# Transformer block with latent attention, retention and a gated convolutional FFN

A Trainium2 kernel in Tile, and a series of changes to it. Each change is traced through the code, then its result is given.

The kernel runs one block over 2048 tokens in 16 tiles of 128: a norm, latent attention and retention, their output projection, and a feed-forward part whose 22 hidden blocks pass through a short convolution and a gate. Operands are split into a high and a low float32r part, and `mm3` adds three TensorE products in PSUM. The feed-forward part runs per half of the tokens: `up` forms seven products per hidden block and stores the gated result in `g_s`, and `down` multiplies it by `w_down` in two passes `q`. While `down` works on half 0, `z1_early` begins to bring in the attention rows of half 1; `half_1_forms` finishes this afterwards and adds their projection. The rows are staged in `u`, `raws`, `ms`, `ys` and `fs`. The tile framework follows the accesses to each buffer in code order and sets the waits between engines and DMAs.

## The inputs

The reference program's inputs, by name, type and shape:

~~~text
x: float32 [1, 2048, 1024]
positions: int32 [1, 2048]
attn_norm_w: float32 [1, 1024]
w_in: float32 [1, 1024, 2464]
ret_gn_w: float32 [1, 512]
mla_q_norm_w: float32 [1, 256]
w_uq: float32 [1, 256, 768]
mla_kv_norm_w: float32 [1, 128]
w_ukv: float32 [1, 128, 1024]
w_out: float32 [1, 1024, 1024]
ffn_norm_w: float32 [1, 1024]
w_up: float32 [1, 1024, 5632]
conv_w: float32 [1, 3, 5632]
conv_b: float32 [1, 5632]
w_down: float32 [1, 2816, 1024]
final_norm_w: float32 [1024]
~~~

## The kernel

This version passes the check below. Parts that the changes do not touch are left out, as marked.

~~~python
import math
from contextlib import ExitStack
import numpy as np
import concourse.bacc as bacc
import concourse.bass as bass
import concourse.tile as tile
from concourse import mybir
from concourse.bass_utils import run_bass_kernel_spmd
F32 = mybir.dt.float32
F32R = mybir.dt.float32r
I32 = mybir.dt.int32
AF = mybir.ActivationFunctionType
ALU = mybir.AluOpType
AX = mybir.AxisListType.X
PSUM = bass.MemoryType.PSUM
DRAM = bass.MemoryType.DRAM
P = 128
D = 1024
S = 2048
NT = S // P
KC = D // P
HALF = S // 2
TH = HALF // P
H = 8
DFF = 2816
NFB = DFF // P
EPS = 1e-6
MLA_W = 416
ATT_SCALE = 96 ** -0.5
NEG = -1e30
MAGIC = 12582912.0
TWO_PI = 2.0 * math.pi
PI_C = (6.25, 0.03125, 0.00193023681640625, TWO_PI - 6.25 - 0.03125 - 0.00193023681640625)
PI_LO = 3.1415925
RSQRT_MAGIC = 1595932665.0
RSQRT_A, RSQRT_B = 0.703952253, 2.38924456
def f32(ap):
    return ap.bitcast(F32)
AHEAD = 2
RET_SHARE = .91
ATT_SHARE = .6
LEAD = 9
Z1_ORDER = (8, 12, 9, 13, 10, 14, 11, 15)
class Block:
    def __init__(self, ctx, tc, a):
        self.ctx, self.tc, self.nc, self.a = ctx, tc, tc.nc, a
    def split(self, hi, lo, src, hi_eng="act", lo_eng="pool"):
        nc = self.nc
        if hi_eng == "act":
            nc.scalar.activation(hi, src, AF.Copy)
        else:
            nc.vector.tensor_copy(hi, src)
        eng = nc.gpsimd if lo_eng == "pool" else nc.vector
        eng.tensor_tensor(lo, src, f32(hi), op=ALU.subtract)
    def mm3(self, out, lh, ll, rh, rl, start, stop):
        mm = self.nc.tensor.matmul
        mm(out, lhsT=lh, rhs=rh, start=start, stop=False)
        mm(out, lhsT=lh, rhs=rl, start=False, stop=False)
        mm(out, lhsT=ll, rhs=rh, start=False, stop=stop)
    def load_split(self, src, shape, w=None, lo_eng="pool", raw=None, prepare=None):
        n = math.prod(shape[1:])
        r = (self.raw.tile([P, D], F32, name="raw") if raw is None else raw)[:, :n]
        if w is None:
            w = self.ring.tile([P, 2, D], F32R, name="w")[:, :, :n]
# ... lines 65 to 72 left out
    def rstd(self, pool, ms, tag, mult=1.0, eps=None, more=None):
        nc = self.nc
        w = ms.shape[-1]
        m2 = 1.0 / (mult * mult)
        v = pool.tile([P, w], F32, name=f"v_{tag}")
        r = pool.tile([P, w], F32, name=f"r_{tag}")
        z = pool.tile([P, w], F32, name=f"z_{tag}")
        if more is not None:
            nc.vector.scalar_tensor_tensor(v, ms, EPS, more, op0=ALU.add, op1=ALU.add)
        elif eps is None:
            nc.vector.tensor_scalar(v, ms, m2, m2 * EPS, op0=ALU.mult, op1=ALU.add)
        else:
            nc.vector.scalar_tensor_tensor(v, ms, m2, eps, op0=ALU.mult, op1=ALU.add)
        nc.vector.tensor_scalar(r.bitcast(I32), v.bitcast(I32), -0.5, RSQRT_MAGIC, op0=ALU.mult, op1=ALU.add)
        nc.vector.tensor_tensor(z, r, r, op=ALU.mult)
        nc.vector.scalar_tensor_tensor(z, z, -0.375 * RSQRT_A, v, op0=ALU.mult, op1=ALU.mult)
        nc.vector.scalar_tensor_tensor(r, z, 0.375 * RSQRT_A * RSQRT_B, r, op0=ALU.add, op1=ALU.mult)
        nc.vector.tensor_tensor(z, r, r, op=ALU.mult)
        nc.vector.scalar_tensor_tensor(z, z, 64.0 / 9.0, v, op0=ALU.mult, op1=ALU.mult)
        nc.vector.scalar_tensor_tensor(z, z, -10.0 / 3.0, z, op0=ALU.add, op1=ALU.mult)
        nc.vector.scalar_tensor_tensor(r, z, 5.0, r, op0=ALU.add, op1=ALU.mult)
        return r
    def norm(self, xt, wb, dst=None):
        nc = self.nc
        sq = self.c1.tile([P, D], F32, name="hn")
        dst = sq if dst is None else dst
        ss = self.cs.tile([P, 1], F32, name="ss")
        nc.scalar.activation(sq, xt, AF.Square, scale=D ** -0.5, accum_out=ss)
        r = self.rstd(self.cs, ss, "n")
        nc.vector.scalar_tensor_tensor(dst, xt, r, wb, op0=ALU.mult, op1=ALU.mult)
        return dst
    def turn(self, hn, hi, lo, psum, pstag, half):
        nc = self.nc
        tp = psum.tile([P, 4, P], F32, name=pstag)
        for k in range(4):
            kc = 4 * half + k
            nc.tensor.transpose(tp[:, k, :], hn[:, kc * P:(kc + 1) * P], self.ident)
        sl = slice(4 * half, 4 * half + 4)
        self.split(hi[:, sl, :], lo[:, sl, :], tp, "act", "dve")
    def rope_angles(self, t0, tmp):
        nc = self.nc
        ang, k, r = (tmp.tile([P, 2, 4, 32], F32, name=n) for n in ("ang", "sk", "sr"))
# ... lines 115 to 127 left out
    def rope_tables(self, t0, r):
        nc, sl = self.nc, slice(t0, t0 + 4)
        nc.scalar.activation(self.cosT[:, sl], r[:, 1], AF.Sin)
        nc.scalar.activation(self.sgnT[:, sl, 32:64], r[:, 0], AF.Sin)
        nc.scalar.activation(self.sgnT[:, sl, 0:32], r[:, 0], AF.Sin, scale=-1.0)
    def rope_fm(self, tok, tf, tmp, psum):
        nc = self.nc
        w = tmp.tile([P, 2, P], F32, name="tw")
# ... lines 136 to 142 left out
        tp = psum.tile([P, 4, P], F32, name="tp")
# ... lines 144 to 148 left out
    def in_mm(self, out, h, W, part):
        wh, wl = W[part]
        for k in range(2):
            kc = 2 * part + k
            self.mm3(out, h[:, 0, kc, :], h[:, 1, kc, :], wh[:, k, :], wl[:, k, :], kc == 0, kc == KC - 1)
    def stage_1(self, early, late):
        nc, a, tc = self.nc, self.a, self.tc
        e1 = early.enter_context(tc.tile_pool(name="me1", bufs=1))
        e2 = early.enter_context(tc.tile_pool(name="me2", bufs=2))
        e3 = early.enter_context(tc.tile_pool(name="me3", bufs=3))
        c1 = late.enter_context(tc.tile_pool(name="m1", bufs=1, side="right"))
        c2 = late.enter_context(tc.tile_pool(name="m2", bufs=2, side="right"))
        c4 = late.enter_context(tc.tile_pool(name="m4", bufs=6, side="right"))
        ps_t = early.enter_context(tc.tile_pool(name="ps_t", bufs=4, space=PSUM))
        ps_m = late.enter_context(tc.tile_pool(name="ps_m", bufs=4, space=PSUM, side="right"))
        xts, hns, hts, lats, owed = {}, {}, {}, {}, []
        def load_x(pair):
            if 2 * pair < NT:
                x2 = self.ring.tile([P, 2, D], F32, name="w")
                nc.sync.dma_start(x2, a["x"][2 * pair * P:(2 * pair + 2) * P, :].rearrange("(t p) d -> p t d", p=P))
                xts[2 * pair], xts[2 * pair + 1] = x2[:, 0], x2[:, 1]
        def squares(tok, lt, ps):
            ss = e2.tile([P, 3], F32, name="ss")
            if tok < NT:
                hns[tok] = e2.tile([P, D], F32, name="hn")
                nc.scalar.activation(hns[tok], xts[tok], AF.Square, scale=D ** -0.5, accum_out=ss[:, 0:1])
            if ps is not None:
                lat = lats[lt] = e2.tile([P, 416], F32, name="lat")
# ... lines 177 to 191 left out
        def turned(tok, half):
            if tok < NT:
                if half == 0:
                    hts[tok] = e3.tile([P, 2, KC, P], F32R, name="hT")
                h = hts[tok]
                self.turn(hns[tok], h[:, 0], h[:, 1], ps_t, "tp", half)
                if half:
                    hns.pop(tok)
                    nc.sync.dma_start(f32(self.hT_s[tok]), f32(h))
        def latent(tok, ps, r):
# ... lines 202 to 205 left out
            k1 = e2.tile([P, 2, 16], F32, name="k1")
            k2 = e2.tile([P, 2, 16], F32, name="k2")
# ... lines 208 to 212 left out
        def latent_turned(tok, cT, kp):
            i = tok % 4
            lat = lats.pop(tok)
            tp = ps_t.tile([P, 4, P], F32, name="tp")
# ... lines 217 to 222 left out
        def rows_out(src, dsts, n, copied=False):
            f = src
            if not copied:
                f = c4.tile([P, 512], F32, name="f")
# ... lines 227 to 233 left out
        def q_rows(j, g, cT):
            ps = ps_m.tile([P, 512], F32, name="pm")
            cs = slice(j * P, (j + 1) * P)
            for r in range(2):
                self.mm3(ps, wn[0][:, r, cs], wn[1][:, r, cs], cT[:, 0, r, :], cT[:, 1, r, :], r == 0, r == 1)
            rows_out(ps, [self.q_s[2 * j + b, g, 0:64] for b in range(2)], 64)
        us, later, flip = {}, [], [False]
        def q_rot(j, sw, g, cT, tf):
            if sw == 0:
                us[j] = c1.tile([P, 2, 512], F32, name="u")
            u = us[j]
            ps = ps_m.tile([P, 512], F32, name="pm")
# ... lines 246 to 252 left out
        def k_rows(j, g, cT):
            ps = ps_m.tile([P, 512], F32, name="pm")
            cs = slice(j * P, (j + 1) * P)
            self.mm3(ps, wkv[0][:, 0, cs], wkv[1][:, 0, cs], cT[:, 0, 2, :], cT[:, 1, 2, :], True, True)
            rows_out(ps, [self.k_s[2 * j + b, g] for b in range(2)], 64)
        def v_rows(i, g, cT):
            tok = 4 * g + i
            sl = slice(i * P, (i + 1) * P)
            ps = ps_m.tile([P, 512], F32, name="pm")
            self.mm3(ps, cT[:, 0, 2, sl], cT[:, 1, 2, sl], wkv[0][:, 1], wkv[1][:, 1], True, True)
            rows_out(ps, [self.v_s[tok * P:(tok + 1) * P, :]], P)
        def unit():
            late = later[:]
            later.clear()
            if owed:
                f, args = owed.pop(0)
                f(*args)
            for f, args in late:
                f(*args)
        def owe(g, cT, kp, tf):
            nc.sync.dma_start(self.kpe_s[g], kp)
            for j in range(4):
                owed.extend([(q_rows, (j, g, cT)), (k_rows, (j, g, cT)),
                             (q_rot, (j // 2, j % 2, g, cT, tf)), (v_rows, (j, g, cT))])
            owed.append((lambda: None, ()))
        x2 = self.ring.tile([P, 2, D], F32, name="w")
# ... lines 279 to 282 left out
        wb = e1.tile([P, D], F32, name="anw")
        nc.sync.dma_start(wb, a["attn_norm_w"].broadcast_to([P, D]))
        squares(0, None, None)
        spare = self.ring.tile([P, 2, D], F32, name="w")
        W = [self.load_split(a["w_mla"][:, 2 * j:2 * j + 2, :], [P, 2, MLA_W], lo_eng=("pool", "dve")[j % 2],
# ... lines 288 to 294 left out
        lnw = e1.tile([P, 384], F32, name="lnw")
# ... lines 296 to 298 left out
        def turn_one():
            t, grp, rot = rots.pop(0)
            latent_turned(t, *grp[1:3])
            next(rot)
            if t % 4 == 3:
                owe(*grp)
        for tok in range(NT):
            g, i = divmod(tok, 4)
            if i == 0:
                done = group
                cT = c2.tile([P, 2, 3, 512], F32R, name="cT")
                kp = c2.tile([34, 512], F32, name="kp")
                tf = c2.tile([P, 2, 512], F32, name="tf")
# ... lines 312 to 314 left out
            last, ps = ps, ps_m.tile([P, 512], F32, name="pm")
# ... lines 316 to 318 left out
            for part in range(4):
# ... lines 320 to 340 left out
                if tok == 1:
# ... lines 342 to 345 left out
                    if part == 2:
                        wkv = self.load_split(a["w_ukv"], [P, 2, 512], c1.tile([P, 2, D], F32R, name="wkv"))
# ... lines 348 to 371 left out
    def ret_pools(self, ctx):
        tc = self.tc
        self.hp = ctx.enter_context(tc.tile_pool(name="rh", bufs=2))
        self.r1 = ctx.enter_context(tc.tile_pool(name="r1", bufs=1))
        self.r2 = ctx.enter_context(tc.tile_pool(name="r2", bufs=2))
        self.pr_m = ctx.enter_context(tc.tile_pool(name="pr_m", bufs=1, space=PSUM))
        self.pr_x = ctx.enter_context(tc.tile_pool(name="pr_x", bufs=2, space=PSUM))
    def att_pools(self, ctx):
        nc, a, tc = self.nc, self.a, self.tc
        self.kp = ctx.enter_context(tc.tile_pool(name="ak", bufs=5, side="right"))
        self.b1 = b1 = ctx.enter_context(tc.tile_pool(name="a1", bufs=1, side="right"))
        self.b2 = ctx.enter_context(tc.tile_pool(name="a2", bufs=2, side="right"))
        self.b3 = ctx.enter_context(tc.tile_pool(name="a3", bufs=3, side="right"))
        self.pa_m = ctx.enter_context(tc.tile_pool(name="pa_m", bufs=1, space=PSUM, side="right"))
        self.pa_s = ctx.enter_context(tc.tile_pool(name="pa_s", bufs=2, space=PSUM, side="right"))
        self.pa_o = ctx.enter_context(tc.tile_pool(name="pa_o", bufs=1, space=PSUM, side="right"))
        self.unit = b1.tile([P, P], F32R, name="unit")
        nc.scalar.activation(self.unit, self.ident, AF.Copy)
        m = b1.tile([P, 640], F32R, name="mqk")
        r = self.raw.tile([P, D], F32, name="raw")[:, :640]
# ... lines 392 to 394 left out
        self.ones = b1.tile([P, 2], F32R, name="ones")
        nc.vector.memset(f32(self.ones), 1.0)
        self.vts = [b1.tile([P, 4, 160], F32R, name=f"v{i}") for i in range(5)]
# ... lines 398 to 412 left out
    def centred(self, r):
        nc = self.nc
        v = r[:, :, 256:384].rearrange("p k (h d) -> p k h d", d=64)
        m = self.cv.tile([P, 2, 2], F32, name="wm")
        nc.vector.tensor_reduce(m, v, axis=AX, op=ALU.add)
        nc.vector.tensor_scalar(m, m, -1.0 / 64, None, op0=ALU.mult)
        nc.gpsimd.tensor_tensor(v, v, m.unsqueeze(3).broadcast_to([P, 2, 2, 64]), op=ALU.add)
    def ret_weights(self, p, j):
        w = self.load_split(self.a["w_ret"][p][:, 2 * j:2 * j + 2, :], [P, 2, 512], lo_eng="dve" if j % 2 else "pool", prepare=self.centred)
        self.Wr.setdefault(p, []).append(w)
    def out_weights(self, kcs):
        for kc in kcs:
            wh, wl = self.load_split(self.a["w_out"][kc * P:(kc + 1) * P, :], [P, D], lo_eng="pool" if kc % 2 else "dve")
            self.Wo[kc] = [(wh[:, dh * 512:(dh + 1) * 512], wl[:, dh * 512:(dh + 1) * 512]) for dh in range(2)]
    def out_weights_att(self, kc):
        r = self.u2.rearrange("p a b -> p (a b)")
        self.nc.sync.dma_start(r, self.a["w_out"][kc * P:(kc + 1) * P, :])
        self.Wo[kc] = []
        for w, dh in zip(self.slots(1), range(2)):
            self.split(w[:, 0:512], w[:, 512:], r[:, dh * 512:(dh + 1) * 512])
            self.Wo[kc].append((w[:, 0:512], w[:, 512:]))
    def next_weights(self, p):
        self.Wr.pop(p)
        if p < 2:
            for j in range(4):
                self.ret_weights(p + 2, j)
        else:
            self.out_weights(range(4, 8) if p == 2 else range(4))
    def ret_stream(self):
        nc, a = self.nc, self.a
        hs, pend = {}, None
        def load(ch):
            if ch < 8 and ch not in hs:
                t = hs[ch] = []
                for tt in range(2):
                    h = self.hp.tile([P, 2, KC, P], F32R, name="h")
                    nc.sync.dma_start(f32(h), f32(self.hT_s[2 * ch + tt]))
                    t.append(h)
# ... lines 451 to 496 left out
    def ret_chunk(self, p, ch, W, hs):
        nc, c1, c2, px = self.nc, self.r1, self.r2, self.pr_x
        mm = nc.tensor.matmul
        qk = c2.tile([P, 2, 4, 64], F32, name="qk")
        vg = c2.tile([P, 2, 256], F32, name="vg")
        V = c2.tile([P, 2, 2, 2, 64], F32R, name="V")
        sg = c2.tile([P, 2, P], F32, name="sg")
        for tt in range(2):
            tok = 2 * ch + tt
            ps = self.pr_m.tile([P, 512], F32, name="pm")
# ... lines 507 to 510 left out
            X = ps[:, 0:256].rearrange("p (h two d) -> p h two d", two=2, d=32)
            t1 = c1.tile([P, 4, 2, 32], F32, name="t1")
            t2 = c1.tile([P, 4, 2, 32], F32, name="t2")
# ... lines 514 to 521 left out
        S = c1.tile([P, 2, 4, 2, 64], F32R, name="S")
        self.split(S[:, :, :, 0, :], S[:, :, :, 1, :], qk, "act", "pool")
        th = c1.tile([P, 2, P], F32, name="th")
        nc.scalar.activation(th, vg[:, :, P:], AF.Tanh, scale=0.5)
        nc.vector.scalar_tensor_tensor(sg, th, 1.0, vg[:, :, P:], op0=ALU.add, op1=ALU.mult)
        vs = c1.tile([P, 2, 2, 64], F32, name="vs")
# ... lines 528 to 531 left out
        tq = px.tile([P, 2, 256], F32, name="x")
        tk = px.tile([P, 2, 256], F32, name="x")
# ... lines 534 to 539 left out
        Q = c1.tile([P, 2, 256], F32R, name="Q")
        K = c1.tile([P, 2, 256], F32R, name="K")
        Qs = c1.tile([P, 2, 256], F32R, name="Qs")
# ... lines 543 to 546 left out
        SC = c1.tile([P, 2, 2, 384], F32R, name="SC")
        for x in range(2):
            ps = px.tile([P, 512], F32, name="x")
# ... lines 550 to 557 left out
        R = self.R[p]
        if ch:
            G = c1.tile([P, 2, 64], F32, name="G")
            Rst = c1.tile([P, 2, 2, 64], F32R, name="Rst")
# ... lines 562 to 564 left out
        o = c2.tile([P, 4, 64], F32, name="o")
        for ib in range(2):
            ps = px.tile([P, 512], F32, name="x")
# ... lines 568 to 582 left out
        if ch < 7:
            pr = px.tile([P, 512], F32, name="x")
# ... lines 585 to 595 left out
        sq = c1.tile([P, 4, 64], F32, name="gsq")
        nc.scalar.activation(sq, o, AF.Square, scale=0.125)
        s2 = c2.tile([P, 4], F32, name="gs2")
# ... lines 599 to 603 left out
        tm = px.tile([P, 2, P], F32, name="x")
        for ib in range(2):
            nc.tensor.transpose(tm[:, ib, :], o[:, 2 * ib:2 * ib + 2, :], self.ident)
        m = c2.tile([P, 2, P], F32, name="m")
# ... lines 608 to 610 left out
    def att_chunk(self, h, c):
        if (h, c) not in self.kv:
            nc = self.nc
            r = self.raw.tile([P, D], F32, name="raw")
# ... lines 615 to 618 left out
            k = self.kp.tile([98, 2, 512], F32R, name="k")
# ... lines 620 to 624 left out
    def att_max(self, h, g):
        nc, b2 = self.nc, self.b2
        q = b2.tile([98, 2, 512], F32R, name="q")
        r = self.raw.tile([P, D], F32, name="raw")
        nc.sync.dma_start(r[0:96, 0:512], self.q_s[h, g])
        self.split(q[0:96, 0], q[0:96, 1], r[0:96, 0:512])
        mx = b2.tile([P, 4, 4], F32, name="mx")
        for i in range(4):
            for c in range(g + 1):
                k, _ = self.att_chunk(h, c)
                w = min(512, (4 * g + i + 1) * P - c * 512)
                N = max(w, 256)
                ps = self.pa_m.tile([P, 512], F32, name="sm")
# ... lines 638 to 643 left out
        nm = b2.tile([P, 4], F32, name="nm")
        nc.vector.tensor_reduce(nm, mx[:, :, :g + 1], axis=AX, op=ALU.max, negate=True)
        n2 = b2.tile([P, 4, 2], F32R, name="n2")
        self.split(n2[:, :, 0], n2[:, :, 1], nm, "dve", "dve")
        yield 1, q
        row = self.pa_m.tile([P, 512], F32, name="sm")
# ... lines 650 to 653 left out
    def att_group(self, h, g, q):
        nc, b2, b3 = self.nc, self.b2, self.b3
        mm = nc.tensor.matmul
        o2 = self.pa_o.tile([P, 512], F32, name="o2")
        o3 = self.pa_o.tile([P, 512], F32, name="o3")
        den = b2.tile([P, 512], F32, name="den")
        nkb = 4 * g + 4
        pcs = {}
        def score(kb):
# ... lines 663 to 666 left out
            ps = self.pa_s.tile([P, 512], F32, name="s")
# ... lines 668 to 673 left out
            pc = b3.tile([P, 2, 512], F32R, name="pc")
# ... lines 675 to 686 left out
        def value(kb):
            pc, vt, r0 = pcs.pop(kb)
            mm(o2[:, r0:], lhsT=vt[:, 0:P], rhs=pc[:, 0, r0:], start=kb == 0, stop=kb == nkb - 1)
            mm(o3[0:96, r0:], lhsT=vt[:, 64:160], rhs=pc[:, 1, r0:], start=kb == 0, stop=kb == nkb - 1)
        def finish():
            dps = self.pa_m.tile([P, 512], F32, name="sm")
# ... lines 693 to 698 left out
            if h == H - 1:
                flat = [d[g].rearrange("h i p -> (h i p)").rearrange("(a x) -> a x", x=32) for d in (self.den_s, self.denl_s, self.rden_s)]
                rc = b2.tile([P, 2, 32], F32, name="rc")
# ... lines 702 to 715 left out
        t = b2.tile([P, 512], F32, name="ot")
        nc.scalar.activation(t, o2, AF.Copy)
        tl = self.b1.tile([P, 512], F32, name="otl")
        nc.scalar.activation(tl[0:96], o3[0:96], AF.Copy)
        nc.gpsimd.tensor_tensor(t[0:64], t[0:64], tl[0:64], op=ALU.add)
        nc.sync.dma_start(self.denl_s[g, h].rearrange("i p -> (i p)").unsqueeze(0), tl[64:65])
        dn = b3.tile([P, 2, 512], F32R, name="pc")
        self.split(dn[:, 0], dn[:, 1], den, "act", "pool")
        rs = slice((h % 2) * 64, (h % 2) * 64 + 64)
        for j in range(2):
# ... lines 726 to 729 left out
    def out_pools(self, ctx):
        nc, a, tc = self.nc, self.a, self.tc
        self.mp = ctx.enter_context(tc.tile_pool(name="cm", bufs=3))
        self.c1 = ctx.enter_context(tc.tile_pool(name="c1", bufs=1))
        self.cs = ctx.enter_context(tc.tile_pool(name="cs", bufs=3))
        self.yp = ctx.enter_context(tc.tile_pool(name="cy", bufs=3))
        self.pu = ctx.enter_context(tc.tile_pool(name="pc_u", bufs=3, space=PSUM))
        self.mx = {}
        self.fnw = self.c1.tile([P, D], F32, name="rowwt")
        nc.sync.dma_start(self.fnw, a["ffn_norm_w"].broadcast_to([P, D]))
    def ret_load(self, t, r, m):
        self.nc.sync.dma_start(r, self.mix_s[t])
        self.split(m[:, 0], m[:, 1], r, "act", "pool")
    def heads_in(self, t, r, rd):
        nc = self.nc
        nc.sync.dma_start(r, self.mixa_s[t].rearrange("a p k x -> p a k x"))
        for j in range(2):
            src = self.rden_s[t // 4, :, t % 4, :].rearrange("(k two) x -> two k x", two=2)[j:j + 1]
            nc.sync.dma_start(rd[j * 64:(j + 1) * 64], src.broadcast_to([64, 4, P]))
    def heads_sum(self, r, rd):
        self.nc.gpsimd.tensor_tensor(r[:, 0], r[:, 0], r[:, 1], op=ALU.add)
        self.nc.gpsimd.tensor_tensor(r[:, 0], r[:, 0], rd, op=ALU.mult)
    def att_load(self, t, r, rd, m):
        self.heads_in(t, r, rd)
        self.heads_sum(r, rd)
        self.split(m[:, 0], m[:, 1], r[:, 0], "act", "pool")
    def out_load(self, t):
        mx = self.mx[t] = [self.mp.tile([P, 2, 4, P], F32R, name="m") for _ in range(2)]
        self.ret_load(t, self.raw.tile([P, 4, P], F32, name="raw"), mx[0])
        self.att_load(t, self.raw.tile([P, 2, 4, P], F32, name="raw"), self.mp.tile([P, 4, P], F32, name="rd", bufs=1), mx[1])
    def out_mm(self, pss, m, kc, start, stop):
        for dh in range(2):
            wh, wl = self.Wo[kc][dh]
            self.mm3(pss[dh], m[:, 0, kc % 4, :], m[:, 1, kc % 4, :], wh, wl, start, stop)
    def out_add(self, y, pss):
        for dh in range(2):
            ds_ = slice(dh * 512, (dh + 1) * 512)
            self.nc.vector.tensor_tensor(y[:, ds_], pss[dh], y[:, ds_], op=ALU.add)
    def out_tile(self, t):
        nc, mx = self.nc, self.mx.pop(t)
        y = self.yp.tile([P, D], F32, name="y")
        nc.sync.dma_start(y, self.a["x"][t * P:(t + 1) * P, :])
        pss = [self.pu.tile([P, 512], F32, name="u") for _ in range(2)]
        for kc in range(KC):
            self.out_mm(pss, mx[kc // 4], kc, kc == 0, kc == KC - 1)
            if kc < KC - 1:
                yield 1280
        self.out_add(y, pss)
        yield 1280
        hn = self.norm(y, self.fnw)
        self.owed = [(self.y_s[t], y), (self.hn_s[t], hn)]
    def out_stream(self):
        for t in range(TH):
            while (H - 1, t // 4) not in self.att_done:
                yield 0
# ... lines 785 to 793 left out
    def pay(self):
        for d, s in self.owed:
            self.nc.sync.dma_start(d, s)
        self.owed = []
    def ffn_pools(self, ctx):
        nc, a, tc = self.nc, self.a, self.tc
        fx = ctx.enter_context(tc.tile_pool(name="fx", bufs=1))
        self.cs = ctx.enter_context(tc.tile_pool(name="fs", bufs=1))
        self.pb = ctx.enter_context(tc.tile_pool(name="pb", bufs=8, space=PSUM))
        self.u = fx.tile([P, 2, 1026], F32, name="u")
        self.u2 = fx.tile([P, 2, 512], F32, name="u2")
        self.p1 = fx.tile([P, 512], F32, name="p1")
        self.cw = fx.tile([P, 2 * NFB, 4], F32, name="cw")
        self.tail = fx.tile([P, NFB, 2, 2], F32, name="tail")
        self.raws = [self.raw.tile([P, D], F32, name="raw") for _ in range(2)] + [fx.tile([P, D], F32, name=f"xr{i}") for i in range(2)]
        nc.sync.dma_start(self.cw, a["conv"])
    def slots(self, n, dtype=F32R):
        r = []
        for _ in range(n):
            w = self.ring.tile([P, 2, D], dtype, name="w")
            r += [w[:, 0], w[:, 1]]
        return r
    def aside_slots(self):
        if self.ms is None:
            self.ms = self.slots(1)
        self.ys, self.fs = self.slots(1, F32), self.slots(2, F32)
    def bank(self):
        return self.pb.tile([P, 512], F32, name="b")
    def slot_split(self, src, n, lo_eng="pool"):
        s = self.order[self.turn_ % len(self.order)]
        self.turn_ += 1
        self.split(s[:, 0:512], s[:, 512:], src, "act", lo_eng)
        return tuple(x.rearrange("p (k f) -> p k f", f=n) for x in (s[:, 0:512], s[:, 512:]))
    def token_forms(self, i, x0, x1):
        nc, F = self.nc, self.F
        b = []
        for x in (x0, x1):
            for half in range(2):
                t = self.bank()
                for k in range(4):
                    kc = 4 * half + k
                    nc.tensor.transpose(t[:, k * P:(k + 1) * P], x[:, kc * P:(kc + 1) * P], self.ident)
                b.append(t)
        b11, b21, b12, b22 = b
        t1, t2, t3, t4 = (self.u.rearrange("p a b -> p (a b)")[:, 4 + k * 512:4 + (k + 1) * 512] for k in range(4))
        sl = slice(i * P, (i + 1) * P)
        def put(n, src, lo_eng):
            self.split(F[:, n, 0, :, sl], F[:, n, 1, :, sl], src.rearrange("p (k x) -> p k x", k=4), "act", lo_eng)
        put(0, b11, "dve")
        nc.vector.tensor_copy(t4, b11)
        nc.scalar.activation(t3, b12, AF.Copy)
        nc.vector.tensor_tensor(t1, b12, t4, op=ALU.subtract)
        nc.vector.tensor_tensor(t2, b22, t1, op=ALU.subtract)
        put(1, t2, "pool")
        nc.vector.tensor_tensor(t3, b22, t3, op=ALU.subtract)
        put(6, t3, "pool")
        put(4, t1, "pool")
        nc.vector.tensor_tensor(t4, b21, t2, op=ALU.subtract)
        put(2, t4, "pool")
        put(3, b22, "dve")
        put(5, b21, "dve")
    def half_0_forms(self):
        nc, hn = self.nc, self.fs
        def rows(i):
            for j in range(2):
                nc.sync.dma_start(hn[2 * (i % 2) + j], self.hn_s[4 * j + i])
        def tile_out(t):
            m, y = self.ms[t % 2].rearrange("p (a k x) -> p a k x", a=2, k=4), self.ys[t % 2]
            pss = [self.bank() for _ in range(2)]
            for kc in range(4):
                self.out_mm(pss, m, kc, kc == 0, kc == 3)
            self.out_add(y, pss)
            nc.sync.dma_start(self.y_s[t], y)
            if t + 2 < NT:
                self.z0_load(t + 2)
        for t in (8, 9):
            self.z0_load(t)
        rows(0)
        rows(1)
        tile_out(8)
        for i in range(4):
            if i:
                tile_out(9 + 2 * i - 1)
            tile_out(9 + 2 * i) if i < 3 else None
            self.token_forms(i, hn[2 * (i % 2)], hn[2 * (i % 2) + 1])
            if i < 2:
                rows(i + 2)
            if i == 0:
                self.up_load(0)
        tile_out(15)
        self.up_start(0)
    def z0_load(self, t):
        m, r = self.ms[t % 2].rearrange("p (a k x) -> p a k x", a=2, k=4), self.raws[t % 2][:, 0:512].rearrange("p (k x) -> p k x", k=4)
        self.ret_load(t, r, m)
        self.nc.sync.dma_start(self.ys[t % 2], self.a["x"][t * P:(t + 1) * P, :])
    def heads_load(self, n):
        t = Z1_ORDER[n]
        self.hr = self.fs[n % 2].rearrange("p (a k x) -> p a k x", a=2, k=4)
        self.hd = self.fs[2 + n % 2].rearrange("p (a k x) -> p a k x", a=2, k=4)[:, 0]
        self.heads_in(t, self.hr, self.hd)
    def heads_store(self, n):
        self.heads_sum(self.hr, self.hd)
        self.nc.sync.dma_start(self.mixn_s[n], self.hr[:, 0])
    def z1_load(self, n):
        r = (self.raws[n % 2][:, 0:512] if n > 1 else self.u.rearrange("p a b -> p (a b)")[:, n * 512:(n + 1) * 512]).rearrange("p (k x) -> p k x", k=4)
        m = self.ms[n % 2].rearrange("p (a k x) -> p a k x", a=2, k=4)
        self.nc.sync.dma_start(r, self.mixn_s[n])
        self.split(m[:, 0], m[:, 1], r, "act", "pool")
    def z1_early(self, n):
        if n % 4 == 2 and n < 4 * TH:
            self.heads_load(n // 4)
        if n % 4 == 1 and 4 < n < 4 * TH + 4:
            self.heads_store(n // 4 - 1)
        if n == 2 * NFB - 3:
            self.nc.sync.dma_start(self.u2.rearrange("p a b -> p (a b)"), self.a["ffn_norm_w"].broadcast_to([P, D]))
            self.ms = self.slots(1)
        if n >= 2 * NFB - 2:
            self.z1_load(n - (2 * NFB - 2))
    def half_1_forms(self):
        nc, hn, fnw = self.nc, self.fs, self.u2.rearrange("p a b -> p (a b)")
        for n in range(2):
            nc.sync.dma_start(self.ys[n], self.y_s[Z1_ORDER[n]])
        self.up_load(0)
        self.pay()
        ss = {}
        def scaled(n):
            t = Z1_ORDER[n]
            r = self.rstd(self.cs, ss.pop(n), "n")
            nc.vector.scalar_tensor_tensor(hn[n % 4], self.ys[n % 2], r, fnw, op0=ALU.mult, op1=ALU.mult)
            nc.sync.dma_start(self.y_s[t], self.ys[n % 2])
            if n + 2 < TH:
                nc.sync.dma_start(self.ys[n % 2], self.y_s[Z1_ORDER[n + 2]])
        for n, t in enumerate(Z1_ORDER):
            m, y = self.ms[n % 2].rearrange("p (a k x) -> p a k x", a=2, k=4), self.ys[n % 2]
            pss = [self.bank() for _ in range(2)]
            for kc in range(4, 8):
                self.out_mm(pss, m, kc, kc == 4, kc == 7)
            if n + 2 < TH:
                self.z1_load(n + 2)
            if n:
                scaled(n - 1)
            self.out_add(y, pss)
            ss[n] = self.cs.tile([P, 1], F32, name=f"ss{n % 2}")
            nc.scalar.activation(hn[n % 4], y, AF.Square, scale=D ** -0.5, accum_out=ss[n])
            if n in (3, 5):
                self.token_forms(n // 2 - 1, hn[(n - 3) % 4], hn[(n - 2) % 4])
        self.up_start(1, 1)
        scaled(TH - 1)
        self.token_forms(2, hn[0], hn[1])
        for _ in range(3):
            next(self.prep)
        self.token_forms(3, hn[2], hn[3])
    def up_load(self, fb):
        if fb < NFB:
            for j in range(2):
                self.nc.sync.dma_start(self.raws[(2 * fb + j + 2) % 4], self.a["w_up"][j * NFB + fb].rearrange("p k f -> p (k f)"))
    def up_start(self, half, lead=None):
        self.order, self.turn_, self.prep = self.slots(6), 0, self.all_forms(half)
        for _ in range(LEAD if lead is None else lead):
            next(self.prep)
    def all_forms(self, half):
        yield from self.weight_forms()
        for _ in range(3):
            yield
        self.down_begin(half)
        for n in range(2):
            yield from self.down_prepare(n)
    def weight_forms(self):
        nc, a = self.nc, self.a
        t1, t2 = (self.fs[0][:, k * 512:(k + 1) * 512] for k in range(2))
        sub = lambda o, x, y: nc.gpsimd.tensor_tensor(o, x, y, op=ALU.subtract)
        W = self.W = {}
        def raw(fb, j, k):
            return self.raws[(2 * fb + j + 2) % 4][:, k * 512:(k + 1) * 512]
        def put(fb, n, src):
            W[fb, n] = self.slot_split(src, P)
        for fb in range(NFB):
            self.up_load(fb + 1)
            g0, g1, v0, v1 = (raw(fb, j, k) for j in range(2) for k in range(2))
            put(fb, 0, g0)
# ... lines 974 to 990 left out
    def up(self, half):
# ... lines 992 to 998 left out
        def product(fb, n):
            ps = self.bank()
            wh, wl = self.W.pop((fb, n))
            for kc in range(4):
                self.mm3(ps, wh[:, kc, :], wl[:, kc, :], F[:, n, 0, kc, :], F[:, n, 1, kc, :], kc == 0, kc == 3)
            next(prep, None)
            return ps
        def add(out, ps, x):
            nc.vector.tensor_tensor(out, ps, x, op=ALU.add)
        def conv(acc, fb, j):
            w0, w1, w2, b = (self.cw[:, j * NFB + fb, k:k + 1] for k in range(4))
            x = u[:, j]
            nc.scalar.activation(acc, x[:, 2:1026], AF.Identity, scale=w2, bias=b)
            nc.vector.scalar_tensor_tensor(acc, x[:, 1:1025], w1, acc, op0=ALU.mult, op1=ALU.add)
            nc.vector.scalar_tensor_tensor(acc, x[:, 0:1024], w0, acc, op0=ALU.mult, op1=ALU.add)
# ... lines 1014 to 1016 left out
        for fb in range(NFB):
            nc.scalar.activation(p1, product(fb, 0), AF.Copy)
            add(u2, product(fb, 1), p1)
            add(u3, product(fb, 6), u2)
            if owed:
# ... lines 1022 to 1028 left out
            if fb < NFB - 1:
                conv(av, fb, 1)
            add(u[:, 0, 514:], product(fb, 3), u2)
            add(u[:, 0, 2:514], product(fb, 5), p1)
            conv(ag, fb, 0)
            if fb == NFB - 1:
                conv(av, fb, 1)
            if half == 0:
                nc.vector.tensor_copy(self.tail[:, fb], u[:, :, 1024:])
            th = u[:, 0, 2:]
            nc.scalar.activation(th, ag, AF.Tanh, scale=0.5)
            nc.vector.scalar_tensor_tensor(ag, th, 1.0, ag, op0=ALU.add, op1=ALU.mult)
            nc.vector.scalar_tensor_tensor(ag, ag, 0.5, av, op0=ALU.mult, op1=ALU.mult)
            owed = (self.g_s[half, fb], ag)
        nc.sync.dma_start(*owed)
    def down_load(self, n):
        if n < 2 * NFB:
            q, fb = divmod(n, NFB)
            self.nc.sync.dma_start(self.raws[n % 2], self.a["w_down"][fb * P:(fb + 1) * P, :])
            self.nc.sync.dma_start(self.raws[2 + n % 2][:, 0:512], self.g_s[self.half, fb][:, q * 512:(q + 1) * 512])
    def down_begin(self, half):
        self.half, self.rows = half, {}
        self.turn_ = self.turn_ % len(self.order)
        self.down_load(0)
        self.down_load(1)
    def down_prepare(self, n):
        if n < 2 * NFB:
            if n == 2 * NFB - 6 and self.half == 0:
                self.order, self.turn_ = self.order[6:], 0
            w = self.raws[n % 2]
            r = self.rows[n] = [self.slot_split(self.raws[2 + n % 2][:, 0:512], P, "dve")]
            yield
            for dh in range(2):
                r.append(self.slot_split(w[:, dh * 512:(dh + 1) * 512], 512))
                yield
            self.down_load(n + 2)
    def down(self, half, ctx):
        nc, a = self.nc, self.a
        yp = ctx.enter_context(self.tc.tile_pool(name="dy", bufs=5, side="right"))
        d1 = ctx.enter_context(self.tc.tile_pool(name="d1", bufs=2, side="right"))
        onw = d1.tile([P, D], F32, name="rowwt", bufs=1)
        nc.sync.dma_start(onw, a["final_norm_w"].broadcast_to([P, D]))
        def finish(t, y, pss):
            for dh in range(2):
                ds_ = slice(dh * 512, (dh + 1) * 512)
                nc.vector.tensor_tensor(y[:, ds_], pss[dh], y[:, ds_], op=ALU.add)
        def close(t, y):
            ss = self.cs.tile([P, 2], F32, name="ss2")
            sq = d1.tile([P, 512], F32, name="sq")
            for dh in range(2):
                nc.scalar.activation(sq, y[:, dh * 512:(dh + 1) * 512], AF.Square, scale=D ** -0.5, accum_out=ss[:, dh:dh + 1])
            y0, y1 = y[:, 0:512], y[:, 512:]
            nc.gpsimd.tensor_tensor(y0, y0, onw[:, 0:512], op=ALU.mult)
            r = self.rstd(self.cs, ss[:, 0:1], "n", more=ss[:, 1:2])
            nc.scalar.activation(y0, y0, AF.Copy, scale=r)
            nc.vector.scalar_tensor_tensor(y1, y1, r, onw[:, 512:], op0=ALU.mult, op1=ALU.mult)
            self.owed.append((a["out"][t * P:(t + 1) * P, :], y))
        def block(n, t):
            q, fb = divmod(n, NFB)
            (gh, gl), *wd = self.rows[n]
            for dh in range(2):
                wh, wl = (x[:, 0, :] for x in wd[dh])
                self.mm3(banks[t][dh], gh[:, t, :], gl[:, t, :], wh, wl, fb == 0, fb == NFB - 1)
        def prepare(n):
            for _ in self.down_prepare(n):
                pass
        for _ in self.prep:
            pass
        for q in range(2):
            t0 = half * TH + q * 4
            banks = [[self.bank() for _ in range(2)] for _ in range(4)]
            last = 4 if half and q else 1
            for fb in range(NFB - last):
                n = q * NFB + fb
                if fb == 2:
                    self.pay()
                if fb == NFB - 5:
                    ys = []
                    for t in range(4):
                        ys.append(yp.tile([P, D], F32, name="y"))
                        nc.sync.dma_start(ys[t], self.y_s[t0 + t])
                for t in range(4):
                    block(n, t)
                prepare(n + 2)
                if half == 0:
                    if q and NFB - 6 <= fb < NFB - 2:
                        self.out_weights_att(fb - NFB + 10)
                    self.z1_early(n)
            for k in range(last - 2):
                prepare(2 * NFB - last + 2 + k)
            for t in range(4):
                for n in range((q + 1) * NFB - last, (q + 1) * NFB):
                    block(n, t)
                finish(t0 + t, ys[t], banks[t])
                if half and q:
                    close(t0 + t, ys[t])
                    self.pay()
            if not (half and q):
                prepare((q + 1) * NFB + 1)
                if half == 0:
                    self.z1_early((q + 1) * NFB - 1)
                for t in range(4):
                    close(t0 + t, ys[t])
    def run(self):
        tc, ctx = self.tc, self.ctx
        dp = ctx.enter_context(tc.tile_pool(name="scratch", bufs=1, space=DRAM))
        self.hT_s = dp.tile([NT, P, 2, KC, P], F32R, name="hT_s")
        self.q_s = dp.tile([H, 4, 96, 512], F32, name="q_s")
        self.k_s = dp.tile([H, 4, 64, 512], F32, name="k_s")
        self.kpe_s = dp.tile([4, 34, 512], F32, name="kpe_s")
        self.v_s = dp.tile([S, H * 64], F32, name="v_s")
        self.mix_s = dp.tile([NT, P, 4, P], F32, name="mix_s")
        self.mixa_s = dp.tile([NT, 2, P, 4, P], F32, name="mixa_s")
        self.rden_s = dp.tile([4, H, 4, P], F32, name="rden_s")
        self.y_s = dp.tile([NT, P, D], F32, name="y_s")
        self.mixn_s = dp.tile([TH, P, 4, P], F32, name="mixn_s")
        self.hn_s = dp.tile([TH, P, D], F32, name="hn_s")
        self.g_s = dp.tile([2, NFB, P, HALF], F32, name="g_s")
        self.den_s = dp.tile([4, H, 4, P], F32, name="den_s")
        self.denl_s = dp.tile([4, H, 4, P], F32, name="denl_s")
        c0 = ctx.enter_context(tc.tile_pool(name="c0", bufs=1))
        self.ident = c0.tile([P, P], F32, name="ident")
        self.ring = ctx.enter_context(tc.tile_pool(name="ring", bufs=8))
        self.raw = ctx.enter_context(tc.tile_pool(name="raw", bufs=2))
        self.Wr, self.Wo, self.owed, self.ms = {}, {}, [], None
        with ExitStack() as keep, ExitStack() as right:
            c = keep.enter_context(tc.tile_pool(name="cst", bufs=1))
            self.fr = c.tile([P, 32], F32, name="fr")
            self.pt = c.tile([P, NT], F32, name="pt")
            self.pt_i = c.tile([P, NT], I32, name="pt_i")
            self.cosT = c.tile([P, NT, 32], F32, name="cos_tm")
            self.sgnT = c.tile([P, NT, 64], F32, name="sgn_tm")
            self.gam = c.tile([P, 2, 4, 2], F32, name="gam")
            self.eps = c.tile([P, 4, 4], F32, name="eps")
            self.gst = c.tile([P, 4, 2], F32, name="gst")
            self.gnw = c.tile([P, 4], F32, name="gnw")
            self.mask = c.tile([P, 256], F32, name="mask")
            self.R = [c.tile([P, 2, 64], F32, name=f"R{p}") for p in range(4)]
            self.cv = keep.enter_context(tc.tile_pool(name="cv", bufs=2))
# ... lines 1168 to 1190 left out
        for half in range(2):
            with ExitStack() as forms:
                self.F = forms.enter_context(tc.tile_pool(name="tf", bufs=1, side="right")).tile([P, 7, 2, 4, 512], F32R, name="F")
# ... lines 1194 to 1249 left out
def kernel(**inputs):
    arrays = host_arrays(**inputs)
    nc = bacc.Bacc("TRN2", target_bir_lowering=False, num_devices=1)
    a = {n: nc.dram_tensor(f"in_{n}", v.shape, mybir.dt.from_np(v.dtype), kind="ExternalInput").ap() for n, v in arrays.items()}
    a["out"] = nc.dram_tensor("out", (S, D), F32, kind="ExternalOutput").ap()
    with tile.TileContext(nc) as tc, ExitStack() as ctx:
        Block(ctx, tc, a).run()
    r = run_bass_kernel_spmd(nc, [{f"in_{n}": v for n, v in arrays.items()}], core_ids=[0])
    return r.results[0]["out"].reshape(1, S, D)
~~~

## The check

Each version is built for the chip and then run in the instruction-level simulator with its race detector on. The run must end, and the outputs must be finite and agree with the reference within bounds. A version can fail by a data race (a PSUM bank conflict among them), a semaphore race, a deadlock, NaN or inf, wrong values, a read of memory that it has not written, or a refusal by the build. The simulator fills memory that was never written with NaN and refuses most reads of bytes that still belong to an earlier tile. Tile gives a tile its slot at its first write; tiles of one tag take their slots in the order in which the code first writes them, while other ready work may be reordered; a deadlock over slots is found when the kernel is built.

## Change 1, to the kernel above

~~~diff
--- before.py
+++ after.py
@@ -895,7 +895,7 @@
         self.heads_sum(self.hr, self.hd)
         self.nc.sync.dma_start(self.mixn_s[n], self.hr[:, 0])
     def z1_load(self, n):
-        r = (self.raws[n % 2][:, 0:512] if n > 1 else self.u.rearrange("p a b -> p (a b)")[:, n * 512:(n + 1) * 512]).rearrange("p (k x) -> p k x", k=4)
+        r = self.u.rearrange("p a b -> p (a b)")[:, n % 4 * 512:(n % 4 + 1) * 512].rearrange("p (k x) -> p k x", k=4)
         m = self.ms[n % 2].rearrange("p (a k x) -> p a k x", a=2, k=4)
         self.nc.sync.dma_start(r, self.mixn_s[n])
         self.split(m[:, 0], m[:, 1], r, "act", "pool")
@@ -1110,8 +1110,8 @@
                 for t in range(4):
                     block(n, t)
                 prepare(n + 2)
-                if half == 0:
-                    if q and NFB - 6 <= fb < NFB - 2:
+                if half == 0 and q:
+                    if NFB - 6 <= fb < NFB - 2:
                         self.out_weights_att(fb - NFB + 10)
                     self.z1_early(n)
             for k in range(last - 2):
@@ -1125,8 +1125,8 @@
                     self.pay()
             if not (half and q):
                 prepare((q + 1) * NFB + 1)
-                if half == 0:
-                    self.z1_early((q + 1) * NFB - 1)
+                if half == 0 and q:
+                    self.z1_early(2 * NFB - 1)
                 for t in range(4):
                     close(t0 + t, ys[t])
     def run(self):
~~~

The change has z1_load stage every row through one of four 512-wide slices of u, and calls z1_early only while q is 1. Two things are to be checked: whether the slice of u that z1_load fills holds no value still needed, by token_forms among others, and whether heads_store has written each of the eight rows of mixn_s before z1_load reads it.

`z1_load` takes columns `n % 4 * 512` to `(n % 4 + 1) * 512` of `u`, and 4 × 512 = 2048 fits into its 2052. The DMA into a slice is followed at once by the `split` that reads it. `token_forms` writes `t1` to `t4` before reading them, so it keeps nothing in `u` between calls. The staging loses no value.

`NFB` is 22, so `q` at 1 gives n from 22 to 43. `heads_load` asks for `n % 4 == 2 and n < 4 * TH`: n = 22, 26 and 30 load rows 5, 6 and 7. `heads_store` then runs at n = 25, 29 and 33 for the same three rows. Rows 0 to 4 have their stores at n = 5, 9, 13, 17 and 21, all with `q` at 0, where `z1_early` is no longer called.

At n = 42, `z1_load(0)` issues `self.nc.sync.dma_start(r, self.mixn_s[n])` on row 0. Nothing has written that row, so every element read is the simulator's NaN.

Verdict: it produces NaN or inf.

Result: the version produced NaN or inf.

~~~text
NonfiniteError: mixn_s_66 has 65536 nan elements, 100%
~~~

## Change 2, to the kernel above

~~~diff
--- before.py
+++ after.py
@@ -913,16 +913,7 @@
         nc, hn, fnw = self.nc, self.fs, self.u2.rearrange("p a b -> p (a b)")
         for n in range(2):
             nc.sync.dma_start(self.ys[n], self.y_s[Z1_ORDER[n]])
-        self.up_load(0)
         self.pay()
-        ss = {}
-        def scaled(n):
-            t = Z1_ORDER[n]
-            r = self.rstd(self.cs, ss.pop(n), "n")
-            nc.vector.scalar_tensor_tensor(hn[n % 4], self.ys[n % 2], r, fnw, op0=ALU.mult, op1=ALU.mult)
-            nc.sync.dma_start(self.y_s[t], self.ys[n % 2])
-            if n + 2 < TH:
-                nc.sync.dma_start(self.ys[n % 2], self.y_s[Z1_ORDER[n + 2]])
         for n, t in enumerate(Z1_ORDER):
             m, y = self.ms[n % 2].rearrange("p (a k x) -> p a k x", a=2, k=4), self.ys[n % 2]
             pss = [self.bank() for _ in range(2)]
@@ -930,15 +921,19 @@
                 self.out_mm(pss, m, kc, kc == 4, kc == 7)
             if n + 2 < TH:
                 self.z1_load(n + 2)
-            if n:
-                scaled(n - 1)
             self.out_add(y, pss)
-            ss[n] = self.cs.tile([P, 1], F32, name=f"ss{n % 2}")
-            nc.scalar.activation(hn[n % 4], y, AF.Square, scale=D ** -0.5, accum_out=ss[n])
+            h, ss = hn[n % 4], self.cs.tile([P, 1], F32, name="ss")
+            nc.scalar.activation(h, y, AF.Square, scale=D ** -0.5, accum_out=ss)
+            nc.sync.dma_start(self.y_s[t], y)
+            r = self.rstd(self.cs, ss, "n")
+            nc.vector.scalar_tensor_tensor(h, y, r, fnw, op0=ALU.mult, op1=ALU.mult)
+            if n + 2 < TH:
+                nc.sync.dma_start(self.ys[n % 2], self.y_s[Z1_ORDER[n + 2]])
+            if n == 1:
+                self.up_load(0)
             if n in (3, 5):
                 self.token_forms(n // 2 - 1, hn[(n - 3) % 4], hn[(n - 2) % 4])
         self.up_start(1, 1)
-        scaled(TH - 1)
         self.token_forms(2, hn[0], hn[1])
         for _ in range(3):
             next(self.prep)
~~~

In half_1_forms the change scales each row in the iteration that sums it, dropping the deferred scaled, and issues up_load(0) after the second tile. Two things are to be checked: whether each of the four hn buffers holds its scaled row until token_forms has read it, and whether up_load(0) and z1_load use buffers of raws that do not clash at the new place.

Iteration n writes `hn[n % 4]` twice, first as scratch of the `Square` and then with the scaled row. Rows 0 and 1 lie in `hn[0]` and `hn[1]`; `token_forms` reads them at n = 3, and rows 4 and 5 replace them at n = 4 and 5. Rows 2 and 3 are read at n = 5 and replaced at n = 6 and 7. The last two `token_forms` calls read rows 4 to 7. Each replacement follows its reader in the code, so it waits. `up_start(1, 1)` takes one step of `weight_forms`, which borrows `self.fs[0]`, while `hn[0]` holds row 4; the kernel above holds row 4 there at that call too. Every buffer keeps its row.

`up_load(0)` fills `raws[(2 * fb + j + 2) % 4]`, that is 2 and 3. `z1_load` uses `raws[n % 2]`, that is 0 and 1. `up_load(1)`, which writes 0 and 1, comes inside `up_start`, after row 7 was split at n = 5. The first `put` also follows `up_load(0)`, so the new place is sound.

Verdict: it passes the check.

Result: the version passed the check.

## Change 3, to the kernel above

~~~diff
--- before.py
+++ after.py
@@ -1026,8 +1026,7 @@
             add(u[:, 1, 514:], ps, u3)
             add(u2, ps, u2)
             add(u[:, 1, 2:514], product(fb, 2), u3)
-            if fb < NFB - 1:
-                conv(av, fb, 1)
+            conv(av, fb, 1)
             add(u[:, 0, 514:], product(fb, 3), u2)
             add(u[:, 0, 2:514], product(fb, 5), p1)
             conv(ag, fb, 0)
~~~

The change makes the earlier conv(av, fb, 1) in up run for every fb, leaving the later call for the last fb in place. Two things are to be checked: whether conv computes acc afresh from u[:, 1], whatever acc held before, and whether u[:, 1] is unchanged between the two calls when fb is NFB - 1.

The first instruction of `conv` is `nc.scalar.activation(acc, x[:, 2:1026], AF.Identity, scale=w2, bias=b)`. It writes all 1024 columns of `acc` from `x` and the weights. The two `scalar_tensor_tensor` instructions then add the other taps to that fresh value. Whatever `acc` held before is never read, so a second call replaces the first call's result.

For `fb` 21 these lines lie between the two calls: the adds into `u[:, 0, 514:]` and `u[:, 0, 2:514]`, and `conv(ag, fb, 0)`. They write plane 0 of `u` and `ag`. `u` is `[P, 2, 1026]`, so plane 0 ends at flat column 1025 and plane 1 begins at 1026. The products between them also step `prep`, but in the kernel above plane 1 already has to survive those same products before the later `conv(av, fb, 1)` reads it.

Both calls therefore see the same `u[:, 1]` and the same weights. `av` holds block 21's convolution when the final multiply into `ag` reads it; the extra call costs only time.

Verdict: it passes the check.

Result: the version passed the check.

## Change 4, to the kernel above

~~~diff
--- before.py
+++ after.py
@@ -886,29 +886,17 @@
         m, r = self.ms[t % 2].rearrange("p (a k x) -> p a k x", a=2, k=4), self.raws[t % 2][:, 0:512].rearrange("p (k x) -> p k x", k=4)
         self.ret_load(t, r, m)
         self.nc.sync.dma_start(self.ys[t % 2], self.a["x"][t * P:(t + 1) * P, :])
-    def heads_load(self, n):
+    def z1_load(self, n, r=None):
         t = Z1_ORDER[n]
-        self.hr = self.fs[n % 2].rearrange("p (a k x) -> p a k x", a=2, k=4)
-        self.hd = self.fs[2 + n % 2].rearrange("p (a k x) -> p a k x", a=2, k=4)[:, 0]
-        self.heads_in(t, self.hr, self.hd)
-    def heads_store(self, n):
-        self.heads_sum(self.hr, self.hd)
-        self.nc.sync.dma_start(self.mixn_s[n], self.hr[:, 0])
-    def z1_load(self, n):
-        r = (self.raws[n % 2][:, 0:512] if n > 1 else self.u.rearrange("p a b -> p (a b)")[:, n * 512:(n + 1) * 512]).rearrange("p (k x) -> p k x", k=4)
-        m = self.ms[n % 2].rearrange("p (a k x) -> p a k x", a=2, k=4)
-        self.nc.sync.dma_start(r, self.mixn_s[n])
-        self.split(m[:, 0], m[:, 1], r, "act", "pool")
+        r = (self.raws[n % 2] if r is None else r).rearrange("p (a k x) -> p a k x", a=2, k=4)
+        self.att_load(t, r, self.p1.rearrange("p (k x) -> p k x", k=4), self.ms[n % 2].rearrange("p (a k x) -> p a k x", a=2, k=4))
     def z1_early(self, n):
-        if n % 4 == 2 and n < 4 * TH:
-            self.heads_load(n // 4)
-        if n % 4 == 1 and 4 < n < 4 * TH + 4:
-            self.heads_store(n // 4 - 1)
         if n == 2 * NFB - 3:
             self.nc.sync.dma_start(self.u2.rearrange("p a b -> p (a b)"), self.a["ffn_norm_w"].broadcast_to([P, D]))
             self.ms = self.slots(1)
         if n >= 2 * NFB - 2:
-            self.z1_load(n - (2 * NFB - 2))
+            k = n - (2 * NFB - 2)
+            self.z1_load(k, self.u.rearrange("p a b -> p (a b)")[:, k * D:(k + 1) * D])
     def half_1_forms(self):
         nc, hn, fnw = self.nc, self.fs, self.u2.rearrange("p a b -> p (a b)")
         for n in range(2):
~~~

The change removes heads_load and heads_store and has z1_load run att_load itself, staging through u or raws with p1 for the reciprocal denominators. Two things are to be checked: whether p1 holds no live value whenever att_load fills it, across successive tiles too, and whether the 1024-wide pieces of u and raws keep both planes of mixa_s until the split into ms.

`p1` is `[P, 512]`, exactly the 4 × 128 reciprocals of a tile. In `up` each block writes it by `nc.scalar.activation(p1, product(fb, 0), AF.Copy)` and last reads it in the add into `u[:, 0, 2:514]`. The fills start at n = 42 of `down`, after that half's blocks are formed, and `up` for half 1 writes `p1` again before reading it. Within `att_load` two DMAs fill 64 partitions each, and the multiply reads all 128. The next tile's DMAs follow that read in the code and wait for it. No live value is lost.

Both planes of `mixa_s[t]` take 2 × 4 × 128 = 1024 columns. Tiles 0 and 1 use `u` at 0:1024 and 1024:2048, and their splits precede the first `token_forms`. Tiles 2 to 7 alternate `raws[0]` and `raws[1]`, each 1024 wide. `up_load(0)` fills `raws[2]` and `raws[3]`, and `up_load(1)` comes only in `up_start`. The sum of the planes, the multiply and the split follow each load in order, so both planes stay until used.

Verdict: it passes the check.

Result: the version passed the check.

## Change 5, on top of change 4

~~~diff
--- before.py
+++ after.py
@@ -740,18 +740,14 @@
     def ret_load(self, t, r, m):
         self.nc.sync.dma_start(r, self.mix_s[t])
         self.split(m[:, 0], m[:, 1], r, "act", "pool")
-    def heads_in(self, t, r, rd):
+    def att_load(self, t, r, rd, m):
         nc = self.nc
         nc.sync.dma_start(r, self.mixa_s[t].rearrange("a p k x -> p a k x"))
         for j in range(2):
             src = self.rden_s[t // 4, :, t % 4, :].rearrange("(k two) x -> two k x", two=2)[j:j + 1]
             nc.sync.dma_start(rd[j * 64:(j + 1) * 64], src.broadcast_to([64, 4, P]))
-    def heads_sum(self, r, rd):
-        self.nc.gpsimd.tensor_tensor(r[:, 0], r[:, 0], r[:, 1], op=ALU.add)
-        self.nc.gpsimd.tensor_tensor(r[:, 0], r[:, 0], rd, op=ALU.mult)
-    def att_load(self, t, r, rd, m):
-        self.heads_in(t, r, rd)
-        self.heads_sum(r, rd)
+        nc.gpsimd.tensor_tensor(r[:, 0], r[:, 0], r[:, 1], op=ALU.add)
+        nc.gpsimd.tensor_tensor(r[:, 0], r[:, 0], rd, op=ALU.mult)
         self.split(m[:, 0], m[:, 1], r[:, 0], "act", "pool")
     def out_load(self, t):
         mx = self.mx[t] = [self.mp.tile([P, 2, 4, P], F32R, name="m") for _ in range(2)]
@@ -857,30 +853,25 @@
         def rows(i):
             for j in range(2):
                 nc.sync.dma_start(hn[2 * (i % 2) + j], self.hn_s[4 * j + i])
-        def tile_out(t):
-            m, y = self.ms[t % 2].rearrange("p (a k x) -> p a k x", a=2, k=4), self.ys[t % 2]
-            pss = [self.bank() for _ in range(2)]
-            for kc in range(4):
-                self.out_mm(pss, m, kc, kc == 0, kc == 3)
-            self.out_add(y, pss)
-            nc.sync.dma_start(self.y_s[t], y)
-            if t + 2 < NT:
-                self.z0_load(t + 2)
         for t in (8, 9):
             self.z0_load(t)
         rows(0)
         rows(1)
-        tile_out(8)
         for i in range(4):
-            if i:
-                tile_out(9 + 2 * i - 1)
-            tile_out(9 + 2 * i) if i < 3 else None
             self.token_forms(i, hn[2 * (i % 2)], hn[2 * (i % 2) + 1])
             if i < 2:
                 rows(i + 2)
             if i == 0:
                 self.up_load(0)
-        tile_out(15)
+            for t in (8 + 2 * i, 9 + 2 * i):
+                m, y = self.ms[t % 2].rearrange("p (a k x) -> p a k x", a=2, k=4), self.ys[t % 2]
+                pss = [self.bank() for _ in range(2)]
+                for kc in range(4):
+                    self.out_mm(pss, m, kc, kc == 0, kc == 3)
+                self.out_add(y, pss)
+                nc.sync.dma_start(self.y_s[t], y)
+                if t + 2 < NT:
+                    self.z0_load(t + 2)
         self.up_start(0)
     def z0_load(self, t):
         m, r = self.ms[t % 2].rearrange("p (a k x) -> p a k x", a=2, k=4), self.raws[t % 2][:, 0:512].rearrange("p (k x) -> p k x", k=4)
@@ -901,16 +892,7 @@
         nc, hn, fnw = self.nc, self.fs, self.u2.rearrange("p a b -> p (a b)")
         for n in range(2):
             nc.sync.dma_start(self.ys[n], self.y_s[Z1_ORDER[n]])
-        self.up_load(0)
         self.pay()
-        ss = {}
-        def scaled(n):
-            t = Z1_ORDER[n]
-            r = self.rstd(self.cs, ss.pop(n), "n")
-            nc.vector.scalar_tensor_tensor(hn[n % 4], self.ys[n % 2], r, fnw, op0=ALU.mult, op1=ALU.mult)
-            nc.sync.dma_start(self.y_s[t], self.ys[n % 2])
-            if n + 2 < TH:
-                nc.sync.dma_start(self.ys[n % 2], self.y_s[Z1_ORDER[n + 2]])
         for n, t in enumerate(Z1_ORDER):
             m, y = self.ms[n % 2].rearrange("p (a k x) -> p a k x", a=2, k=4), self.ys[n % 2]
             pss = [self.bank() for _ in range(2)]
@@ -918,15 +900,19 @@
                 self.out_mm(pss, m, kc, kc == 4, kc == 7)
             if n + 2 < TH:
                 self.z1_load(n + 2)
-            if n:
-                scaled(n - 1)
             self.out_add(y, pss)
-            ss[n] = self.cs.tile([P, 1], F32, name=f"ss{n % 2}")
-            nc.scalar.activation(hn[n % 4], y, AF.Square, scale=D ** -0.5, accum_out=ss[n])
+            h, ss = hn[n % 4], self.cs.tile([P, 1], F32, name="ss")
+            nc.scalar.activation(h, y, AF.Square, scale=D ** -0.5, accum_out=ss)
+            nc.sync.dma_start(self.y_s[t], y)
+            r = self.rstd(self.cs, ss, "n")
+            nc.vector.scalar_tensor_tensor(h, y, r, fnw, op0=ALU.mult, op1=ALU.mult)
+            if n + 2 < TH:
+                nc.sync.dma_start(self.ys[n % 2], self.y_s[Z1_ORDER[n + 2]])
+            if n == 1:
+                self.up_load(0)
             if n in (3, 5):
                 self.token_forms(n // 2 - 1, hn[(n - 3) % 4], hn[(n - 2) % 4])
         self.up_start(1, 1)
-        scaled(TH - 1)
         self.token_forms(2, hn[0], hn[1])
         for _ in range(3):
             next(self.prep)
@@ -1014,13 +1000,10 @@
             add(u[:, 1, 514:], ps, u3)
             add(u2, ps, u2)
             add(u[:, 1, 2:514], product(fb, 2), u3)
-            if fb < NFB - 1:
-                conv(av, fb, 1)
+            conv(av, fb, 1)
             add(u[:, 0, 514:], product(fb, 3), u2)
             add(u[:, 0, 2:514], product(fb, 5), p1)
             conv(ag, fb, 0)
-            if fb == NFB - 1:
-                conv(av, fb, 1)
             if half == 0:
                 nc.vector.tensor_copy(self.tail[:, fb], u[:, :, 1024:])
             th = u[:, 0, 2:]
@@ -1098,8 +1081,8 @@
                 for t in range(4):
                     block(n, t)
                 prepare(n + 2)
-                if half == 0:
-                    if q and NFB - 6 <= fb < NFB - 2:
+                if half == 0 and q:
+                    if NFB - 6 <= fb < NFB - 2:
                         self.out_weights_att(fb - NFB + 10)
                     self.z1_early(n)
             for k in range(last - 2):
@@ -1113,8 +1096,8 @@
                     self.pay()
             if not (half and q):
                 prepare((q + 1) * NFB + 1)
-                if half == 0:
-                    self.z1_early((q + 1) * NFB - 1)
+                if half == 0 and q:
+                    self.z1_early(2 * NFB - 1)
                 for t in range(4):
                     close(t0 + t, ys[t])
     def run(self):
@@ -1129,7 +1112,6 @@
         self.mixa_s = dp.tile([NT, 2, P, 4, P], F32, name="mixa_s")
         self.rden_s = dp.tile([4, H, 4, P], F32, name="rden_s")
         self.y_s = dp.tile([NT, P, D], F32, name="y_s")
-        self.mixn_s = dp.tile([TH, P, 4, P], F32, name="mixn_s")
         self.hn_s = dp.tile([TH, P, D], F32, name="hn_s")
         self.g_s = dp.tile([2, NFB, P, HALF], F32, name="g_s")
         self.den_s = dp.tile([4, H, 4, P], F32, name="den_s")
~~~

The change folds the attention-loading helpers into att_load, puts half_0_forms' tile products after token_forms, scales rows at once in half_1_forms, calls conv once per part, and limits z1_early to q of 1. Two things are to be checked: whether every n on which z1_early acts is reached with q at 1, and whether ms[t % 2] and ys[t % 2] hold tile t at its product.

`z1_early` in the version it starts from acts on n = 41, 42 and 43 only. With `NFB` 22, `q` at 1 and `fb` 0 to 20 give n = 22 to 42, and `self.z1_early(2 * NFB - 1)` adds 43. With `q` at 0, n never passes 21. All three acting calls are reached, and `z1_load` goes through `att_load`, so the dropped `mixn_s` is not needed.

`z0_load(8)` and `z0_load(9)` fill both parities. The loop takes t = 8 + 2i and 9 + 2i, so tiles 8 to 15 come once each in order. Each product and store precedes `z0_load(t + 2)` into the same parity, and `token_forms` touches neither `ms` nor `ys`. Tile t is in place at its product.

In `half_1_forms`, rows 0 and 1 are read by `token_forms` at n = 3 before rows 4 and 5 replace them, and rows 2 and 3 at n = 5 before rows 6 and 7. `conv(av, fb, 1)` runs for all 22 blocks after both parts of `u[:, 1]` are written.

Verdict: it passes the check.

Result: the version passed the check.

## Change 6, on top of change 5

~~~diff
--- before.py
+++ after.py
@@ -1000,7 +1000,8 @@
             add(u[:, 1, 514:], ps, u3)
             add(u2, ps, u2)
             add(u[:, 1, 2:514], product(fb, 2), u3)
-            conv(av, fb, 1)
+            if fb < NFB - 1:
+                conv(av, fb, 1)
             add(u[:, 0, 514:], product(fb, 3), u2)
             add(u[:, 0, 2:514], product(fb, 5), p1)
             conv(ag, fb, 0)
~~~

The change puts the call conv(av, fb, 1) in up under the condition fb < NFB - 1. Two things are to be checked: whether av holds the convolution of the current fb when it is multiplied into ag, for the last fb as well, and whether u[:, 1] still holds that block's values, neighbours included, when conv reads it.

The version it starts from fills `av` by one call of `conv(av, fb, 1)` per block. `fb` runs from 0 to 21 and `NFB - 1` is 21, so the new condition is false in the last block and no later call makes up for it. After block 20, `av` holds block 20's convolution of plane 1. In block 21, `conv(ag, fb, 0)` forms the right gate, and `nc.vector.scalar_tensor_tensor(ag, ag, 0.5, av, op0=ALU.mult, op1=ALU.mult)` multiplies it by that old `av`. The first place breaks.

At the second place the adds into `u[:, 1, 514:]` and `u[:, 1, 2:514]` still run for block 21, before the point where the call stood. Plane 1 is right, but its convolution is never taken.

`owed = (self.g_s[half, fb], ag)` stores the wrong product as `g_s[half, 21]`, in both halves. `down` loads it against the last 128 rows of `w_down` and adds it into every output element. The values are finite, yet one hidden block of 22 carries another block's channels, so the output is wrong.

Verdict: it gives wrong values.

Result: the version gave wrong values.

~~~text
output 0 (1, 2048, 1024): relative error 2.979e-01 (under 2e-2 is asked for); farthest at (0, 1868, 641): 5.658637523651123 for -14.122922897338867
~~~

## Change 7, to the kernel above

~~~diff
--- before.py
+++ after.py
@@ -895,7 +895,7 @@
         self.heads_sum(self.hr, self.hd)
         self.nc.sync.dma_start(self.mixn_s[n], self.hr[:, 0])
     def z1_load(self, n):
-        r = (self.raws[n % 2][:, 0:512] if n > 1 else self.u.rearrange("p a b -> p (a b)")[:, n * 512:(n + 1) * 512]).rearrange("p (k x) -> p k x", k=4)
+        r = self.u.rearrange("p a b -> p (a b)")[:, n % 4 * 512:(n % 4 + 1) * 512].rearrange("p (k x) -> p k x", k=4)
         m = self.ms[n % 2].rearrange("p (a k x) -> p a k x", a=2, k=4)
         self.nc.sync.dma_start(r, self.mixn_s[n])
         self.split(m[:, 0], m[:, 1], r, "act", "pool")
~~~

The change has z1_load stage every row of mixn_s through one of four 512-wide slices of u, where rows after the first two went through raws. Two things are to be checked: whether each slice of u is read by its split before token_forms or a later z1_load overwrites it, and whether the leading columns of u are set again before conv reads them in up.

`z1_load(0)` and `z1_load(1)` run in `down` at n = 42 and 43 and take slices 0 and 1. In `half_1_forms` iteration n issues `z1_load(n + 2)`, so rows 2 to 7 take slices 2, 3, 0, 1, 2 and 3. In each call the `split` follows the DMA at once. `token_forms` comes at n = 3 after row 5's split and at n = 5 after row 7's, and writes `t1` to `t4` before reading them. A later write to `u` waits for an earlier overlapping read, so every slice is read in time.

The leading pairs of the two planes are flat columns 0:2 and 1026:1028. The kernel above already overwrites both between the halves: `z1_load(0)` fills 0:512, and `t2` covers 516:1028. In half 1 they must carry the pair that `nc.vector.tensor_copy(self.tail[:, fb], u[:, :, 1024:])` kept, a different one for each of 22 blocks, so they are set per block within `up`. The last `z1_load` comes at n = 5, before `up` for half 1, so `z1_load` disturbs no leading column that `up` sets there.

Verdict: it passes the check.

Result: the version passed the check.

## Change 8, on top of change 5

~~~diff
--- before.py
+++ after.py
@@ -853,11 +853,24 @@
         def rows(i):
             for j in range(2):
                 nc.sync.dma_start(hn[2 * (i % 2) + j], self.hn_s[4 * j + i])
+        def tile_out(t):
+            m, y = self.ms[t % 2].rearrange("p (a k x) -> p a k x", a=2, k=4), self.ys[t % 2]
+            pss = [self.bank() for _ in range(2)]
+            for kc in range(4):
+                self.out_mm(pss, m, kc, kc == 0, kc == 3)
+            self.out_add(y, pss)
+            nc.sync.dma_start(self.y_s[t], y)
+            if t + 2 < NT:
+                self.z0_load(t + 2)
         for t in (8, 9):
             self.z0_load(t)
         rows(0)
         rows(1)
+        tile_out(8)
         for i in range(4):
+            if i:
+                tile_out(9 + 2 * i - 1)
+            tile_out(9 + 2 * i) if i < 3 else None
             self.token_forms(i, hn[2 * (i % 2)], hn[2 * (i % 2) + 1])
             if i < 2:
                 rows(i + 2)
~~~

The change adds a tile_out function to half_0_forms and calls it before token_forms, keeping the existing product loop after token_forms. Two things are to be checked: whether raws[t % 2], filled by z0_load, stays apart from the buffers up_load(0) fills, and whether ms[t % 2] and ys[t % 2] hold tile t at every product that is stored to y_s[t].

`z0_load` stages through `raws[t % 2]`, that is 0 or 1, and `up_load(0)` fills `raws[2]` and `raws[3]`. `up_load(1)`, which writes 0 and 1, comes only with `up_start(0)` after the loop. The buffers stay apart.

`z0_load(8)` and `z0_load(9)` fill both parities. `tile_out(8)` stores the right `y_s[8]` and ends with `z0_load(10)` into `ms[0]` and `ys[0]`; `tile_out(9)` does the same with tile 11. After `token_forms(0, ...)` the kept loop takes t = 8: it multiplies `ms[0]`, which holds tile 10, adds into `ys[0]`, which holds x of tile 10, and stores into `y_s[8]`. This second store follows the first and replaces it, and `y_s[9]` gets tile 11 likewise.

The loop then reloads tiles 10 and 11, and the pattern repeats, so `y_s[8]` to `y_s[13]` hold rows of the tile two further on. For t = 14 no load follows `tile_out(14)`, so the loop adds its product a second time. `half_1_forms` builds on these rows, and the tokens of half 1 come out wrong.

Verdict: it gives wrong values.

Result: the version gave wrong values.

~~~text
output 0 (1, 2048, 1024): relative error 8.624e-01 (under 2e-2 is asked for); farthest at (0, 1122, 474): 16.805381774902344 for -42.5386848449707
~~~
